# A change to a kernel

A Trainium2 kernel in raw Bass. Each change is traced through the code before it is run; then its result is given, and at the end why.

## The inputs

From the reference program:

~~~python
D_MODEL = 1024
BATCH = 1
SEQ = 512
DEPTH = 2
HEAD_DIM = 64
N_HEADS_A = 8
N_HEADS_B = 8
N_KV_HEADS_B = 2
DILATED_BRANCHES = ((128, 1), (512, 4), (2048, 16))
WINDOW_B = 128
REL_BUCKETS = 32
REL_MAX_DIST = 1024
N_REL_HEADS = N_HEADS_A + N_HEADS_B
D_ATTN_IN = (3 * N_HEADS_A + N_HEADS_B + 2 * N_KV_HEADS_B) * HEAD_DIM
D_ATTN_OUT = (N_HEADS_A + N_HEADS_B) * HEAD_DIM
RWKV_HEAD = 64
RWKV_HEADS = D_MODEL // RWKV_HEAD
DECAY_LORA = 64
AAA_LORA = 64
GATE_LORA = 128
D_FF = 4 * D_MODEL
N_ATTN_LAYERS = (DEPTH + 1) // 2
N_RWKV_LAYERS = DEPTH // 2
NORM_EPS = 1e-6
GN_EPS = 64e-5
NEG_INF = -1e30
F32 = jnp.float32
DEPTH_2 = 1
PLE_DIM = 256
S5_WIDTH = 512
S5_GROUP = 16
S5_GROUPS = S5_WIDTH // S5_GROUP
S5_STATE = 64
S5_DT_MIN = 1e-3
S5_DT_MAX = 1e-1
LRU_WIDTH = 1280
LRU_HEADS = 10
LRU_HEAD_DIM = LRU_WIDTH // LRU_HEADS
LRU_C = 8.0
CONV_WIDTH = 4
IN_COLS = 2 * S5_WIDTH + 2 * LRU_WIDTH + 2 * D_MODEL
_drawn_inputs = setup_inputs
def setup_inputs(seed=0):
    out = dict(first_inputs(seed))
    for name, value in second_inputs(seed + 1).items():
        if name != "x":
            out[name + "_2"] = value
    return out
def setup_inputs(seed=0):
    import zlib
    import numpy as np
    out = dict(_drawn_inputs(seed))
    spreads = {}
    factors = {'attn_sink': 8.0,
     'rk_gn_b': 4.613,
     'rk_w1': 5.709,
     'rk_w2': 6.013,
     's5_a_re_2': 64.0,
     's5_a_im_2': 37.576,
     's5_log_dt_2': 45.056,
     's5_b_re_2': 52.864,
     's5_b_im_2': 54.632,
     's5_c_re_2': 52.768,
     's5_c_im_2': 51.952,
     'conv_b_2': 5.697,
     'lru_b_a_2': 44.761,
     'lru_b_x_2': 8.0,
     'g_post_2': 2.849}
    for name, (base, spread) in spreads.items():
        noise = np.random.default_rng([zlib.crc32(name.encode()), seed]).standard_normal(out[name].shape)
        drawn = base * np.exp(spread * noise) if base else spread * noise
        out[name] = __import__('jax').numpy.asarray(drawn.astype(out[name].dtype))
    for name, factor in factors.items():
        out[name] = (out[name] * factor).astype(out[name].dtype)
    return out
~~~

## The kernel

This version passes the check below. Parts that the changes do not touch are left out, as marked.

~~~python
from contextlib import ExitStack
import numpy as np
import concourse.bass as bass
from concourse import mybir
P = 128
SEQ = 512
D = 1024
DT = D // P
FF = 4 * D
FT = FF // P
HEAD = 64
NORM_EPS = 1e-6
# ... lines 13 to 19 left out
CH = 64
NCH = SEQ // CH
# ... lines 22 to 118 left out
for _name, _n in [("eps", 4), ("mean", 4), ("ident", P), ("head_sum", P), ("center", CH), ("iota", SEQ), ("carry", SEQ),
                  ("eye", CH), ("incl", 2 * CH), ("strict", 2 * CH),
                  ("level", 2 * LEVELS * CH)]:
# ... lines 122 to 124 left out
def constants():
# ... lines 126 to 128 left out
    heads = np.kron(np.eye(P // HEAD), np.ones((HEAD, HEAD)))
    put("mean", np.full((P, 4), 1.0 / D))
    put("head_sum", heads)
    put("ident", np.eye(P))
    put("iota", np.broadcast_to(np.arange(SEQ, dtype=np.float32), (P, SEQ)))
    put("carry", np.broadcast_to(np.arange(SEQ) % CH != 0, (P, SEQ)))
    row, col = np.arange(CH)[:, None], np.arange(CH)[None, :]
# ... lines 136 to 142 left out
    put("eye", both(np.eye(CH)))
    put("center", both(np.eye(HEAD) - 1.0 / HEAD))
# ... lines 145 to 163 left out
def program(nc, t, out):
    ctx = ExitStack()
    with ctx:
        def sb(name, width):
            return ctx.enter_context(nc.sbuf_tensor(name, [P, width], F32))
        sems = {}
        def sem(name):
            if name not in sems:
                sems[name] = ctx.enter_context(nc.semaphore(name))
            return sems[name]
        def rounded(name, buf, width, first=0, dtype=F32R):
# ... lines 175 to 177 left out
        ring_hi = ctx.enter_context(nc.sbuf_tensor("ring_hi", [P, RING * BLOCK + CH], F32R))
        h = sb("h", DT * SEQ)
        u = sb("u", DT * PAD + CH)
# ... lines 181 to 188 left out
        arena = sb("arena", ARENA + CH)
        ps = ctx.enter_context(nc.psum_tensor("ps", [P, 8 * SEQ], F32))
# ... lines 191 to 204 left out
        def bank(b, width=SEQ):
            return ps[:, b * SEQ:b * SEQ + width]
# ... lines 207 to 218 left out
        def const(name, i=0, width=P):
            return consts[:, CONSTS[name] + i * width:CONSTS[name] + (i + 1) * width]
# ... lines 221 to 237 left out
        def of_head(a, e):
            return a[e * HEAD:(e + 1) * HEAD, :]
        def chunks(a):
            return a.rearrange("p (c s) -> p c s", c=NCH)
# ... lines 242 to 245 left out
        def parts(d):
            return ps[:, 4 * d * SEQ:(4 * d + 2) * SEQ].rearrange("p (c x s) -> p c x s", c=NCH, x=2)
        def mask(name, i):
            return const(name, i, CH).unsqueeze(1).to_broadcast([P, NCH, CH])
# ... lines 250 to 252 left out
        def derived(at, n=1):
# ... lines 254 to 288 left out
        vTr = take(DT * SEQ)
# ... lines 290 to 296 left out
        mixes = [mix_r, kTr, mix_k, mix_r, vTr, mix_k]
        mix_parts = {0: (r_mix_hi, r_mix_lo), 2: (k_mix_hi, k_mix_lo)}
        top[0] = pair0
        ring_hi_values = rounded("ring_hi_values", ring_hi, RING * BLOCK + CH, dtype=F32)
        of_u, of_ring, of_ring_hi = [[b[:, n * SEQ:(n + 1) * SEQ] for n in range(RING * BLOCK // SEQ)]
                                     for b in (u, ring, ring_hi_values)]
        over_mixes = [take(SEQ) for _ in range(2 * DT)]
        beside = [take(SEQ) for _ in range((ARENA - top[0]) // SEQ - 1)] + [spare[:, :]]
        FEATURES = ["ka", "be", "ro", "kd", "al", "g"]
        homes = [of_u + of_ring_hi[4:], of_ring_hi[0:4] + over_mixes[0:8]]
        feats = [[{name: home[6 * d + n] for n, name in enumerate(FEATURES)} for d in range(2)] for home in homes]
# ... lines 308 to 322 stand in the diff
        o_sb, dev = beside[2:4], beside[4:6]
        joined = [arena[:, pair0 + (8 + 2 * d) * SEQ:pair0 + (10 + 2 * d) * SEQ].rearrange("p (n s) -> p n s", n=2)
                  for d in range(2)]
        for d in range(2):
            R[d]["Ma"], R[d]["alT"] = over_mixes[8 + 2 * d], over_mixes[9 + 2 * d]
            R[d]["M0"], R[d]["M1"] = [over_mixes[14:16], beside[0:2]][d]
            R[d]["Q"], R[d]["step"], R[d]["S"] = R[d]["Ma"], R[d]["alT"], R[d]["T"]
        v_u = [[sq[:, e * SEQ:(e + 1) * SEQ] for e in range(2)], of_ring[2:4]]
        p_end = [[take(NCH) for _ in range(2)] for _ in range(2)]
# ... lines 332 to 336 left out
        def pair_tile(buf, n):
            return buf[:, bass.ds(n(SEQ), SEQ)]
# ... lines 339 to 373 left out
        def key_width(n):
            first, end = key_blocks(n)
            return (end - first) * P
# ... lines 377 to 394 left out
        def _(sp):
# ... lines 396 to 400 left out
            def stream(first, end):
                b = first
                while b < end:
                    step, m = None, 1
                    while b >= RING and b + RING * (m + 1) <= end:
# ... lines 406 to 492 left out
        def _(pe):
            def dense(name, rhs, steps=1, rhs_ready=None, after=None, lead=None, midway=None):
# ... lines 495 to 498 left out
                def product(i, j, x):
# ... lines 500 to 507 left out
                    if rhs_ready is not None:
# ... lines 509 to 524 left out
                def step(i):
                    first = 0
                    if lead is not None:
# ... lines 528 to 538 left out
                    for j in range(first, per):
                        bank_free(i, j)
                        for x in range(k):
                            if midway is not None and x == k // 2:
# ... lines 543 to 545 left out
                        if after is not None:
# ... lines 547 to 553 left out
            def unit_products(n):
                for _ in range(n):
                    nc.tensor.matmul(bank(4)[:, 0:P], const("ident"), const("ident"), start=True, stop=True)
# ... lines 557 to 561 left out
            def mean_columns(squares, first, last, out=bank(7)):
                for b in range(BLOCKS):
                    mm = nc.tensor.matmul(out[:, b:b + 1], squares[:, b * P:(b + 1) * P], const("mean", 0, 1),
                                          start=first and b == 0, stop=last and b == BLOCKS - 1)
                mm.then_inc(sem("sq_used"), 1)
            def spread_root(n):
                pe.wait_ge(sem("root_inverted"), n + 1)
                for b in range(BLOCKS):
                    mm = nc.tensor.matmul(spread_bank(n)[:, b * P:(b + 1) * P], root_inverse(n)[:, b:b + 1].to_broadcast([P, P]),
                                          const("ident"), start=True, stop=True)
# ... lines 572 to 623 left out
            def scores(m):
                for e in range(2):
# ... lines 626 to 629 left out
                    rows, (first, end) = slice(e * HEAD, (e + 1) * HEAD), key_blocks(n)
                    keys = (i if half == 0 else 4) * SEQ
                    at = (i + 4 * half) * SEQ + qi * P
                    nc.tensor.matmul(bank(score_bank(n), key_width(n)), qT[rows, at:at + P],
                                     kT[rows, keys + first * P:keys + end * P], start=True, stop=True
                                     ).then_inc(sem("s_ready"), 1)
            def turn(n):
# ... lines 637 to 639 left out
                for x in range(key_width(n) // P):
                    tr = nc.tensor.transpose(bank(4 + n % 2)[:, x * P:(x + 1) * P],
                                             p_sb[n % 4][:, SINK_AT + x * P:SINK_AT + (x + 1) * P], const("ident"))
                tr.then_inc(sem("pt_ready"), 1)
            def values(m):
                i, half, qi, _ = unit(2 * m)
                first, end = key_blocks(2 * m)
# ... lines 647 to 650 left out
                for x in range(first, end):
                    for e in range(2):
                        at = x * 640 + (i * P if half == 0 else 512) + e * HEAD
                        mm = nc.tensor.matmul(bank(6 + half)[e * HEAD:(e + 1) * HEAD, qi * P:(qi + 1) * P],
                                              vtok[:, at:at + HEAD],
                                              pt_sb[(2 * m + e) % 4][:, (x - first) * P:(x - first + 1) * P],
                                              start=x == first, stop=x == end - 1)
# ... lines 658 to 708 left out
            def head_norm(x):
# ... lines 710 to 712 left out
                nc.tensor.matmul(bank(4 + x % 2), const("head_sum"), sq[:, x % 2 * SEQ:(x % 2 + 1) * SEQ],
                                 start=True, stop=True).then_inc(sem("kk_summed"), 1)
            def hidden_product(n, step, d, b):
                k = 2 * step + d
                rows = slice(d * HEAD, (d + 1) * HEAD) if step < 2 else slice(0, P)
# ... lines 718 to 735 left out
            for m, (name, _) in enumerate(MIXES):
# ... lines 737 to 754 left out
            def each(out, a, b):
                for c in range(NCH):
                    for e in range(2):
                        rows, at = slice(e * HEAD, (e + 1) * HEAD), slice(c * CH, (c + 1) * CH)
                        mm = nc.tensor.matmul(out[rows, at], a[rows, at], b[rows, at], start=True, stop=True)
                return mm
            def each_turned(out, a, by="eye"):
                for c in range(NCH):
                    for e in range(2):
                        rows, at = slice(e * HEAD, (e + 1) * HEAD), slice(c * CH, (c + 1) * CH)
# ... lines 765 to 795 stand in the diff
                        rows, crossed, at = slice(e * HEAD, (e + 1) * HEAD), slice((1 - e) * HEAD, (2 - e) * HEAD), slice(c * CH, (c + 1) * CH)
                        mm = nc.tensor.matmul(columns_of_level(B[d][rows, at], l, 1 - d), R[d]["TT"][rows, at],
                                              columns_of_level(R[d]["X"][rows, at], l, 1 - d), start=True, stop=True)
                        if c == NCH - 1 and e == 1:
                            mm.then_inc(sem("dt_ready"), 1)
                        mm = nc.tensor.matmul(C[d][crossed, at], R[d]["Ma"][rows, at], v_u[0][e][rows, at], start=True, stop=True)
                mm.then_inc(sem("inner_ready"), 1)
            def stacked_half(parity, d, half):
                F = feats[parity][d]
                for c in range(4 * half, 4 * half + 4):
                    at = slice(c * CH, (c + 1) * CH)
                    for name, crossed in (("ka", False), ("be", True)):
                        for e in range(2):
# ... lines 809 to 815 stand in the diff
                for c in range(NCH):
                    for e in range(2):
                        rows, at = slice(e * HEAD, (e + 1) * HEAD), slice(c * CH, (c + 1) * CH)
                        mm = nc.tensor.matmul(columns_of_level(out[rows, at], l, h), a[rows, at],
                                              columns_of_level(b[rows, at], l, h), start=True, stop=True)
                return mm
            A, B, C, O = [[bank(4 * d + x) for d in range(2)] for x in range(4)]
            def out_variances(n):
                for d in range(2):
                    pe.wait_ge(sem("o_squared"), n(2, d + 1))
                    nc.tensor.matmul(O[d], const("head_sum"), dev[d], start=True, stop=True
                                     ).then_inc(sem("var_ready"), 1)
            def pair(parity, n, prev, nxt):
                F = feats[parity]
                def bonus_quarter(x, q):
                    at = slice(q * P, (q + 1) * P)
                    if q == 0:
                        pe.wait_ge(sem("bonus_terms"), n(2, x + 1))
                        pe.wait_ge(sem("inner_added"), n(6, 3 + x))
                    for e in range(2):
                        rows = slice(e * HEAD, (e + 1) * HEAD)
                        mm = nc.tensor.matmul(C[x][rows, at], const("head_sum")[rows, rows], F[x]["kd"][rows, at], start=True, stop=True)
                    if q == 3:
# ... lines 839 to 863 stand in the diff
                    if nxt and l == 2:
                        pe.wait_ge(sem("z_taken"), nxt(6, 2))
                        for d in range(2):
                            hidden_product(nxt, 1, d, 2)
                    for d in range(2):
                        k = 2 * (l - 1) + d
                        if l > 1:
                            pe.wait_ge(sem("t_turned"), n(8, k - 1))
                        pe.wait_ge(sem("x_taken"), n(10, k + 1))
                        if l < LEVELS - 1:
                            each_half(B[d], R[d]["TT"], R[d]["X"], l, 1 - d).then_inc(sem("dt_ready"), 1)
                        else:
                            pe.wait_ge(sem("turned"), n(4, 4))
# ... lines 877 to 883 left out
                        if prev and l == 1 and d == 1:
                            pe.wait_ge(sem("v_turned"), n(1, 1))
                            pe.wait_ge(sem("inner_taken"), n(6, 2))
                            out_variances(prev)
                        if l == 3:
# ... lines 889 to 892 left out
                            if prev:
                                pe.wait_ge(sem("deviation"), prev(2, d + 1))
                            else:
                                pe.wait_ge(sem("v_turned"), n(1, 1))
                                pe.wait_ge(sem("inner_taken"), n(6, 2))
                            stacked_half(parity, 0, d)
                        if l == 4:
                            pe.wait_ge(sem("masked_v"), n(6, 4))
                            pe.wait_ge(sem("turned"), n(4, 2))
                            stacked_half(parity, 1, d)
                if nxt:
                    pe.wait_ge(sem("turned"), n(4, 4))
# ... lines 905 to 907 left out
                def of_step(j, d):
                    c = j if d == 0 else NCH - 1 - j
                    return c, slice(c * CH, (c + 1) * CH)
                def states_added(d):
                    for j in range(NCH - 1):
                        _, at = of_step(j, d)
                        for e in range(2):
                            mm = nc.tensor.matmul(B[d][e * HEAD:(e + 1) * HEAD, at], F[d][("ka", "be")[e]][:, at], v_u[d][e][:, at],
                                                  start=j == 0, stop=True, skip_group_check=True)
                    mm.then_inc(sem("s_ready_rw"), 1)
                def own_outputs(d):
                    for j in range(NCH):
                        _, at = of_step(j, d)
                        for e in range(2):
                            nc.tensor.matmul(O[d][e * HEAD:(e + 1) * HEAD, at], v_u[d][e][:, at], R[d][("M0", "M1")[e]][:, at],
                                             start=j == 0, stop=True, skip_group_check=True)
                def state_outputs(j, d):
                    _, at = of_step(j, d)
                    for e in range(2):
                        rows = slice(e * HEAD, (e + 1) * HEAD)
                        mm = nc.tensor.matmul(O[d][rows, at], R[d]["S"][rows, at], F[d]["ro"][rows, at],
                                              start=False, stop=True, skip_group_check=True)
                    return mm
                def read_by_outputs(d):
                    for j in range(1, NCH):
                        _, at = of_step(j, d)
                        for e in range(2):
                            rows, crossed = slice(e * HEAD, (e + 1) * HEAD), slice((1 - e) * HEAD, (2 - e) * HEAD)
                            mm = nc.tensor.matmul(A[d][rows, at], R[d]["Q"][crossed, at], R[d][("M0", "M1")[e]][crossed, at],
                                                  start=True, stop=True)
                    mm.then_inc(sem("inner_ready"), 1)
                def step_matrices(d):
                    for j in range(1, NCH - 1):
                        _, at = of_step(j, d)
                        for e in range(2):
                            rows, crossed = slice(e * HEAD, (e + 1) * HEAD), slice((1 - e) * HEAD, (2 - e) * HEAD)
                            mm = nc.tensor.matmul(C[d][rows, at], R[d]["Q"][crossed, at], F[d][("ka", "be")[e]][crossed, at],
                                                  start=True, stop=True)
                    mm.then_inc(sem("inner_ready"), 1)
                for d in range(2):
                    pe.wait_ge(sem("t_updated"), n(10, 2 * (LEVELS - 2) + d + 1))
                    pe.wait_ge(sem("inner_taken"), n(6, 3 + d))
                    for j in range(NCH):
                        c, at = of_step(j, d)
                        for e in range(2):
                            crossed = slice((1 - e) * HEAD, (2 - e) * HEAD)
                            mm = nc.tensor.matmul(ps[crossed, 4 * d * SEQ + c * 2 * CH:4 * d * SEQ + (c + 1) * 2 * CH],
                                                  R[d]["T"][crossed, at], joined[d][crossed, :, at], start=True, stop=True)
                    mm.then_inc(sem("inner_ready"), 1)
                pe.wait_ge(sem("inner_taken"), n(6, 5))
# ... lines 958 to 960 left out
                pe.wait_ge(sem("inner_taken"), n(6, 6))
# ... lines 962 to 970 left out
                for j in range(1, NCH):
                    for d in range(2):
                        _, at = of_step(j, d)
                        pe.wait_ge(sem("state_ready"), n(14, 2 * (j - 1) + d + 1))
                        if j == NCH - 1:
# ... lines 976 to 978 left out
                        for e in range(2):
                            rows = slice(e * HEAD, (e + 1) * HEAD)
                            mm = nc.tensor.matmul(B[d][rows, at], R[d]["step"][rows, at], R[d]["S"][rows, at],
                                                  start=False, stop=True, skip_group_check=True)
                        mm.then_inc(sem("s_ready_rw"), 1)
                    if j == 1:
                        read_by_outputs(1)
                    for d in range(2):
                        if j == 2:
                            pe.wait_ge(sem("inner_added"), n(6, 5 + d))
                        if j > 1:
                            state_outputs(j - 1, d)
# ... lines 991 to 1001 stand in the diff
            def last_outputs(x):
                if x == OUT_SUMS_AT:
                    out_variances(last)
                pe.wait_ge(sem("y_split"), x + 1)
            dense("o", lambda x: (tile(y_hi, x), tile(y_lo, x)), lead=last_outputs, midway=summed_squares(5))
            unit_products(5)
            mean_square(5, DT - 1)
            unit_products(2)
            spread_root(5)
            unit_products(16)
            mlp(1, 6)
            def s5_in(p):
# ... lines 1014 to 1018 left out
                for x in range(2):
                    for j in (2 * p, 2 * p + 1):
                        m, rows = j // 4, slice(j % 4 * 32, j % 4 * 32 + 32)
# ... lines 1022 to 1024 left out
            def s5_out(p):
# ... lines 1026 to 1029 left out
                for n in range(4):
                    for j in (2 * p, 2 * p + 1):
                        rows = slice(j % 4 * 32, j % 4 * 32 + 32)
# ... lines 1033 to 1070 left out
        def _(act):
# ... lines 1072 to 1075 left out
            def split_high(b, i=0, step=0):
                slot = slice(b % RING * BLOCK, (b % RING + 1) * BLOCK)
# ... lines 1078 to 1086 left out
            def load_root():
                nc.scalar.activation(small[:, 56:57], const("eps", 3, 1), ACT.Sqrt)
            def root_mean(n):
# ... lines 1090 to 1092 left out
                nc.scalar.activation(root(n), bank(7)[:, 0:BLOCKS], ACT.Sqrt, bias=const("eps", 0, 1)).then_inc(sem("rms_ready"), 1)
# ... lines 1094 to 1141 left out
            for x in range(DT):
# ... lines 1143 to 1148 left out
                nc.scalar.activation(by_block(tile(qT, x))[:, :, ::-1], by_block(bank((FIRST_TILE["qk"] + x) % 2)), ACT.Copy,
                                     scale=float(HEAD) ** -0.5).then_inc(y_taken, 1)
# ... lines 1151 to 1156 left out
            def exponent(n):
                i, half, qi, e = unit(n)
                r, w = n % 4, key_width(n)
                if half == 0:
                    act.wait_ge(sem("s_biased"), n + 1)
                    lowest, at = small[:, r:r + 1], slice(SINK_AT, SINK_AT + w)
                else:
                    act.wait_ge(sem("max_ready"), i * 8 + n % 8 + 1)
                    act.wait_ge(sem("sink_placed"), 4 * (i + 1))
                    lowest, at = small[:, 4 + r:5 + r], slice(SINK_AT - 1, SINK_AT + w)
# ... lines 1167 to 1170 left out
            def turned(n):
# ... lines 1172 to 1180 left out
            for n in range(UNITS):
                exponent(n)
                if n >= 2:
                    turned(n - 2)
                if n % 8 == 4 and n >= 8:
                    output_high(n // 8 - 1)
            turned(UNITS - 2)
            turned(UNITS - 1)
# ... lines 1189 to 1204 left out
            def mlp(n, first_norm):
# ... lines 1206 to 1218 left out
                for half, part in enumerate("ab"):
# ... lines 1220 to 1281 left out
            def take_split(name, dst, after, beside=None, early=0):
# ... lines 1283 to 1286 left out
                for x in range(DT):
                    if wide <= x < DT - AHEAD:
                        split_high(b0 + x + AHEAD)
                    if after is not None and x >= DT - AHEAD:
                        split_high(FIRST_BLOCK[after] + x + AHEAD - DT)
                    take_tile(name, x, tile(dst, x))
                    if beside is not None:
# ... lines 1294 to 1312 left out
            def feature(n, F, step, d, b=3):
# ... lines 1314 to 1318 left out
                elif step == 1:
                    nc.scalar.activation(F[d]["be"], z, ACT.Sigmoid, bias=pair_col("a0", n, d)
# ... lines 1321 to 1323 left out
            def features(n, F, step, b=3):
                for d in range(2):
                    feature(n, F, step, d, b)
            def decays(n, F, d):
                act.wait_ge(sem("decay_scanned"), n(2, d + 1))
                nc.scalar.activation(F[d]["ka"], F[d]["ro"], ACT.Exp, scale=DECAY).then_inc(sem("decays_ready"), 1)
                act.wait_ge(sem("decays_ready"), n(4, 2 * d + 1))
                nc.scalar.activation(F[d]["ro"], F[d]["ro"], ACT.Exp, scale=-DECAY).then_inc(sem("decays_ready"), 1)
            def take_value(x):
                take_tile("rv", x, tile(vTr, x))
# ... lines 1334 to 1372 left out
            features(first, feats[0], 0)
            features(first, feats[0], 1)
            take_value(6)
            for d in range(2):
                decays(first, feats[0], d)
            features(first, feats[0], 2)
            take_value(7)
            def taken(dst, src, name):
                nc.scalar.activation(dst, src, ACT.Copy).then_inc(sem(name), 1)
            def out_logs(n):
                for d in range(2):
                    act.wait_ge(sem("var_ready"), n(2, d + 1))
                    nc.scalar.activation(dev[d], bank(4 * d + 3), ACT.Ln, scale=1.0 / HEAD, bias=const("eps", 1, 1)
                                         ).then_inc(sem("deviation"), 1)
            def out_inverses(n):
                for d in range(2):
                    act.wait_ge(sem("deviation"), n(2, d + 1))
                    nc.scalar.activation(dev[d], dev[d], ACT.Exp, scale=-0.5).then_inc(sem("deviation_inverse"), 1)
            def y_high(n):
                act.wait_ge(sem("pair_done"), n(1, 1))
                nc.scalar.activation(pair_tile(y_hi, n), pair_tile(rT, n), ACT.Copy).then_inc(sem("y_high"), 1)
            def out_squares(n):
                for d in range(2):
                    act.wait_ge(sem("o_copied"), n(2, d + 1))
# ... lines 1397 to 1410 stand in the diff
                        half, made = [columns_of_level(a, l, 1 - d) for a in (R[d]["X"], bank(4 * d))]
                        taken(half, made, "x_taken")
                    if prev and l == 1:
                        out_squares(prev)
                    if nxt and l == 1:
                        nc.scalar.preload_act_table_set("sigmoid_and_others")
                    if nxt and l <= 2:
                        features(nxt, G, l - 1, 2)
                    if prev and l == 2:
                        nc.scalar.preload_act_table_set("natural_log_exp_and_others")
                        out_logs(prev)
                    if prev and l == 3:
                        out_inverses(prev)
                    if nxt and l == 3:
# ... lines 1425 to 1431 stand in the diff
                for d in range(2):
                    act.wait_ge(sem("inner_ready"), n(8, 1 + d))
                    taken(R[d]["Ma"], bank(4 * d + 2), "inner_taken")
                if nxt:
                    for d in range(2):
                        if prev:
                            act.wait_ge(sem("dir_gated"), prev(2, d + 1))
                        feature(nxt, G, 2, d, 3)
                act.wait_ge(sem("inner_ready"), n(8, 3))
                taken(chunks(R[0]["Q"]), parts(0)[:, :, 1, :], "inner_taken")
                for e in range(2):
                    ins = nc.scalar.activation(of_head(chunks(v_u[0][e]), 1 - e), of_head(parts(0), 1 - e)[:, :, 0, :], ACT.Copy)
                ins.then_inc(sem("inner_taken"), 1)
                for j in range(NCH - 1):
                    for d in range(2):
                        c = j if d == 0 else NCH - 1 - j
                        to = c + 1 if d == 0 else c - 1
                        act.wait_ge(sem("s_ready_rw"), n(14, 2 * j + d + 1))
                        if j == 0:
                            act.wait_ge(sem("p_end_ready"), n(2, d + 1))
                        nc.scalar.activation(R[d]["S"][:, to * CH:(to + 1) * CH], bank(4 * d + 1)[:, c * CH:(c + 1) * CH], ACT.Identity,
                                             scale=p_end[parity][d][:, c:c + 1]).then_inc(sem("state_ready"), 1)
                    if nxt and j == 0:
# ... lines 1455 to 1463 stand in the diff
                    act.wait_ge(sem("pair_done"), n(1))
                for d in range(2):
                    act.wait_ge(sem("o_ready_rw"), n(2, d + 1))
                    taken(o_sb[d], bank(4 * d + 3), "o_copied")
            over_pairs(pair)
            nc.scalar.preload_act_table_set("natural_log_exp_and_others")
            out_squares(last)
            out_logs(last)
            out_inverses(last)
# ... lines 1473 to 1480 left out
            for n, (name, x) in enumerate(IN_TILES):
# ... lines 1482 to 1515 left out
            def decay_rates(first, end):
                for x in range(first, end):
# ... lines 1518 to 1575 left out
        def _(dve):
# ... lines 1577 to 1592 left out
            def pre_norm(n, g, split=None, u_hi=None):
                inverse_root(n)
                dve.wait_ge(sem("rstd_ready"), n + 1)
                for x in range(DT + 2):
                    if x < DT:
                        scaled(g, x, tile(h, x), u_tile(x))
                    if split is not None and x >= 2:
# ... lines 1600 to 1611 left out
            def crossed(n, x):
# ... lines 1613 to 1645 left out
            def split_low(name, x):
                b = FIRST_BLOCK[name] + x
                slot = slice(b % RING * BLOCK, (b % RING + 1) * BLOCK)
# ... lines 1649 to 1652 left out
            def post_norm(n, g, buf=wbuf, split=None):
                inverse_root(n)
                dve.wait_ge(sem("rstd_ready"), n + 1)
                for x in range(DT + 2):
# ... lines 1657 to 1662 left out
                    if split is not None and x >= 2:
# ... lines 1664 to 1692 left out
            for half in range(2):
                at = slice(half * SEQ, (half + 1) * SEQ)
# ... lines 1695 to 1766 left out
            def weights(n):
                r, at = n % 4, slice(SINK_AT, SINK_AT + key_width(n))
# ... lines 1769 to 1787 left out
            def phase(j):
# ... lines 1789 to 1791 left out
                iota = const("iota", 0, SEQ)
# ... lines 1793 to 1798 left out
            def mlp(n, first_norm):
                def evacuate(part, j, i=0):
                    t0, done = FIRST_TILE[f"up{n}{part}"], n * FT + "ab".index(part) * FT // 2
# ... lines 1802 to 1804 left out
                def middle(part, j, i=0):
                    t0, done = FIRST_TILE[f"up{n}{part}"], n * FT + "ab".index(part) * FT // 2
# ... lines 1807 to 1811 left out
                for half, part in enumerate("ab"):
# ... lines 1813 to 1836 left out
                for x in range(DT):
# ... lines 1838 to 1841 left out
                    crossed(first_norm + 1, x)
# ... lines 1843 to 1877 left out
            for m, (_, c) in enumerate(MIXES):
                if m == 0:
                    continue
                for x in range(DT + 1 + 2 * (m == 2)):
# ... lines 1882 to 1889 left out
                    if m == 2 and x in (0, 3, 7, DT + 2):
                        split_low("k", (0, 3, 7, DT + 2).index(x))
# ... lines 1892 to 1904 left out
            def ends(a, d):
                return chunks(a)[:, :, CH - 1] if d == 0 else chunks(a)[:, :, 0]
            def decay_sums(n, F, d):
                r = F[d]
                dve.wait_ge(sem("z_taken"), n(6, 1 + d))
                src, dst = (r["ka"], r["ro"]) if d == 0 else (r["ka"][:, ::-1], r["ro"][:, ::-1])
                V_.tensor_tensor_scan(dst, const("carry", 0, SEQ), src, 0.0, ALU.mult, ALU.add
                                      ).then_inc(sem("decay_scanned"), 1)
            def kd_factor(n, F, d):
                dve.wait_ge(sem("z_taken"), n(6, 3 + d))
                TS(F[d]["kd"], F[d]["be"], pair_col("k_a", n), der[:, bass.ds(n(1, OMKA), 1)], ALU.mult, ALU.add
                   ).then_inc(sem("kd_factor"), 1)
            def decayed_kk(n, F, ends_at, d):
                r = F[d]
                to, at, first = [(slice(1, CH), slice(0, CH - 1), 0), (slice(0, CH - 1), slice(1, CH), CH - 1)][d]
                al, by = chunks(r["al"]), chunks(pair_tile(kk, n))
                dve.wait_ge(sem("decays_ready"), n(4, 2 * (d + 1)))
                V_.tensor_copy(ends_at[d], ends(r["ro"], d)).then_inc(sem("p_end_ready"), 1)
                STT(out=al[:, :, to], in0=chunks(r["ro"])[:, :, at], scalar=-1.0, in1=by[:, :, to],
                    op0=ALU.mult, op1=ALU.mult)
                TS(al[:, :, first], by[:, :, first], -1.0, None, ALU.mult).then_inc(sem("al_ready"), 1)
            def decayed_r(n, F, d):
                dve.wait_ge(sem("p_end_ready"), n(2, d + 1))
                dve.wait_ge(sem("al_ready"), n(2, d + 1))
                TT(F[d]["ro"], F[d]["ro"], pair_tile(rT, n), ALU.mult).then_inc(sem("features_v"), 1)
            def bonus_terms(n, F, d):
                r = F[d]
                dve.wait_ge(sem("features_p"), n(2, d + 1))
# ... lines 1933 to 1939 stand in the diff
                        dve.wait_ge(sem("turned"), n(4, 2 * d + 1))
                    TT(by_banks(R[d][name]), of_stacked(e, 0), incl, ALU.mult).then_inc(sem("masked_v"), 1)
            def out_bonus(n, F, d):
                dve.wait_ge(sem("bonus_ready"), n(2, d + 1))
                TT(F[d]["al"], pair_tile(vTr, n), bank(4 * d + 2), ALU.mult).then_inc(sem("bonus_done"), 1)
            def out_scaled(n, d):
                dve.wait_ge(sem("deviation_inverse"), n(2, d + 1))
                TT(o_sb[d], o_sb[d], dev[d], ALU.mult).then_inc(sem("o_scaled"), 1)
            def out_with_bonus(n, F, d):
                dve.wait_ge(sem("o_scaled"), n(2, d + 1))
                dve.wait_ge(sem("bonus_done"), n(2, d + 1))
                STT(out=o_sb[d], in0=o_sb[d], scalar=pair_col("gn_w", n), in1=F[d]["al"], op0=ALU.mult, op1=ALU.add
# ... lines 1952 to 1954 left out
                STT(out=o_sb[d], in0=o_sb[d], scalar=pair_col("gn_b", n), in1=F[d]["g"], op0=ALU.add, op1=ALU.mult
                    ).then_inc(sem("dir_gated"), 1)
            def out_summed(n):
                dve.wait_ge(sem("dir_gated"), n(2, 2))
                TT(pair_tile(rT, n), o_sb[0], o_sb[1], ALU.add).then_inc(sem("pair_done"), 1)
            def y_low(n):
                dve.wait_ge(sem("y_high"), n(1, 1))
                TT(pair_tile(y_lo, n), pair_tile(rT, n), pair_tile(y_hi, n).bitcast(F32), ALU.subtract
                   ).then_inc(sem("y_split"), 1)
# ... lines 1964 to 1979 stand in the diff
                for l in range(1, LEVELS):
                    for d in range(2):
                        k = 2 * (l - 1) + d
                        dve.wait_ge(sem("dt_ready"), n(10, k + 1))
                        old, new, own = [columns_in_chunks(a, l, 1 - d) for a in
                                         (chunks(R[d]["T"]), chunks(bank(4 * d + 1)), mask("level", (1 - d) * LEVELS + l))]
                        V_.copy_predicated(old, own.bitcast(mybir.dt.int32), new).then_inc(sem("t_updated"), 1)
                        if l < LEVELS - 1:
                            dve.wait_ge(sem("t_updated"), n(10, k + 1))
                            V_.transpose(R[d]["TT"], R[d]["T"]).then_inc(sem("t_turned"), 1)
# ... lines 1990 to 2001 left out
                        if prev and (l, d) == (4, 1):
                            for x in range(2):
                                out_scaled(prev, x)
                            for x in range(2):
                                out_with_bonus(prev, G, x)
# ... lines 2007 to 2009 left out
                        if prev and l == 5:
                            out_gated(prev, G, d)
                dve.wait_ge(sem("inner_ready"), n(8, 4))
                V_.tensor_copy(chunks(R[1]["Q"]), parts(1)[:, :, 1, :]).then_inc(sem("inner_added"), 1)
                for e in range(2):
                    ins = V_.tensor_copy(of_head(chunks(v_u[1][e]), 1 - e), of_head(parts(1), 1 - e)[:, :, 0, :])
                ins.then_inc(sem("inner_added"), 1)
                eye = const("eye", 0, CH).unsqueeze(1).to_broadcast([P, NCH - 2, CH])
                for d in range(2):
                    dve.wait_ge(sem("inner_ready"), n(8, 5 + d))
                    TT(chunks(R[d]["step"])[:, 1:NCH - 1], chunks(bank(4 * d + 2))[:, 1:NCH - 1], eye, ALU.add
                       ).then_inc(sem("inner_added"), 1)
                for d in range(2):
                    dve.wait_ge(sem("inner_ready"), n(8, 7 + d))
                    used = slice(1, NCH) if d == 0 else slice(0, NCH - 1)
                    ro = chunks(F[d]["ro"])[:, used]
                    TT(ro, ro, chunks(bank(4 * d))[:, used], ALU.add).then_inc(sem("inner_added"), 1)
                if prev:
                    out_summed(prev)
                if nxt:
                    decayed_kk(nxt, G, p_end[1 - parity], 0)
                    decayed_r(nxt, G, 0)
                out_bonus(n, F, 0)
                if nxt:
                    decayed_kk(nxt, G, p_end[1 - parity], 1)
                    decayed_r(nxt, G, 1)
                out_bonus(n, F, 1)
                if prev:
                    y_low(prev)
            first, last = (lambda per, c=0: c), (lambda per, c=0: (DT - 1) * per + c)
            for d in range(2):
                decay_sums(first, feats[0], d)
            for d in range(2):
                kd_factor(first, feats[0], d)
            for d in range(2):
                decayed_kk(first, feats[0], p_end[0], d)
            for d in range(2):
                decayed_r(first, feats[0], d)
            over_pairs(pair)
            final = feats[(DT - 1) % 2]
# ... lines 2050 to 2094 left out
            def s5_state(j):
# ... lines 2096 to 2099 left out
                lo, hi = slice(0, SEQ), slice(SEQ, 2 * SEQ)
                drive = ps[:, (2 + 2 * (j % 2)) * SEQ:(4 + 2 * (j % 2)) * SEQ]
# ... lines 2102 to 2195 left out
        def _(pool):
# ... lines 2197 to 2200 left out
            def split_low(b, i=0, step=0):
                slot = slice(b % RING * BLOCK, (b % RING + 1) * BLOCK)
# ... lines 2203 to 2208 left out
            def split_stream(first, end):
                assert (end - first) % RING == 0
                with pool.Fori(0, (end - first) // RING) as i:
# ... lines 2212 to 2229 left out
            def features(n, F, d):
                r = F[d]
                pool.wait_ge(sem("kd_factor"), n(2, d + 1))
                G.tensor_tensor(r["kd"], r["kd"], pair_tile(kTr, n), ALU.mult).then_inc(sem("kd_ready"), 1)
                G.tensor_tensor(r["be"], r["be"], pair_tile(kk, n), ALU.mult).then_inc(sem("rate_kk"), 1)
                pool.wait_ge(sem("decays_ready"), n(4, 2 * (d + 1)))
                pool.wait_ge(sem("rate_kk"), n(2, d + 1))
                G.tensor_tensor(r["be"], r["be"], r["ka"], ALU.mult).then_inc(sem("be_ready"), 1)
# ... lines 2238 to 2240 left out
            def units(d):
                eye = const("eye", 0, CH).unsqueeze(1).to_broadcast([P, NCH, CH])
                G.tensor_copy(chunks(R[d]["TT"]), eye).then_inc(sem("tt_filled"), 1)
            def pair(parity, n, prev, nxt):
# ... lines 2245 to 2248 left out
                if nxt:
                    features(nxt, feats[1 - parity], 0)
# ... lines 2251 to 2253 left out
                    features(nxt, feats[1 - parity], 1)
            pool.wait_ge(sem("more_consts_loaded"), 16)
            for eye in eyes:
                G.tensor_copy(eye, const("eye", 0, CH)).then_inc(sem("pads_zeroed"), 1)
            first = lambda per, c=0: c
            pool.wait_ge(sem("kk_ready"), DT)
            features(first, feats[0], 0)
            features(first, feats[0], 1)
# ... lines 2262 to 2299 left out
def lay_out(**inputs):
# ... lines 2301 to 2303 left out
    na = 8 * HEAD
    order = np.concatenate([np.arange(HEAD) + HEAD * hd for pair in range(4) for hd in (pair, pair + 4)])
# ... lines 2306 to 2308 left out
    both = lambda w: np.concatenate([w[0, 0], w[0, 1]], axis=1)
# ... lines 2310 to 2320 left out
    for n in range(2):
        for part, at in (("a", slice(0, half)), ("b", slice(half, FF))):
# ... lines 2323 to 2332 left out
    for d in range(2):
        half = slice(64 * d, 64 * d + 64)
# ... lines 2335 to 2352 left out
    for g in range(S5G):
        j, n, rows = g // 2, S5N * (g % 2), g * 16 % P
        for x, (b, c) in enumerate([("s5_b_re_2", "s5_c_re_2"), ("s5_b_im_2", "s5_c_im_2")]):
# ... lines 2356 to 2371 left out
~~~

## The check

Each version is built for the chip and then run in the instruction-level simulator with its race detector on. The run must end, and the outputs must be finite and agree with the reference within bounds. A version can fail by a data race, a semaphore race, a deadlock, NaN or inf, wrong values, a read of memory that it has not written, or a refusal by the build. The simulator fills memory that was never written with NaN and refuses most reads of bytes that still belong to an earlier tile. The race detector takes semaphore waits and drains, with what follows from them, as order. Queue order serves between TensorE's matmuls and transposes, except in the row-tile case below; on another engine it does not order a compute instruction's write after an earlier compute instruction's read, whatever the distance. It also counts as data races, when nothing orders them, two engines on one PSUM bank and 32-partition quadrant, reads included; two matmuls from different row tiles of one tiling mode into one bank and quadrant; and two Pool instructions in which different Q7 cores both read or both write the same 16 partitions, the cores being counted from each operand's start partition. A wait on an engine's compute instruction covers its earlier compute instructions. Most reads of SBUF or PSUM bytes last written under another tensor's name are refused, padding included.

## Change 1, to the kernel above

~~~diff
--- before.py
+++ after.py
@@ -308,15 +308,17 @@
         of_windows = [[(name, begin + n * SEQ) for n in range(8)] for name, begin in (("u", 0), ("ring_hi", 0), ("arena", pair0))]
         windows = {"u": (u, DT * PAD + CH), "ring_hi": (ring_hi_values, RING * BLOCK + CH), "arena": (arena, ARENA + CH)}
         eyes = [buf[:, width - CH:width] for buf, width in windows.values()]
-        ro_windows = [[home[6 * d + FEATURES.index("ro")] for d in range(2)]
-                      for home in (of_windows[0] + of_windows[1][4:], of_windows[1][0:4] + of_windows[2])]
-        def ro_and_eye(parity, d, rows, at):
-            name, first = ro_windows[parity][d]
+        feature_windows = [[{name: home[6 * d + n] for n, name in enumerate(FEATURES)} for d in range(2)]
+                           for home in (of_windows[0] + of_windows[1][4:], of_windows[1][0:4] + of_windows[2])]
+        def beside_eye(feature, parity, d, rows, at):
+            name, first = feature_windows[parity][d][feature]
             buf, width = windows[name]
             first += at.start
             return bass.AP(buf, rows.start * width + first, [[width, HEAD], [width - CH - first, 2], [1, CH]])
         def of_stacked(e, x):
             return ps[:, (4 * e + 2) * SEQ:(4 * e + 4) * SEQ].rearrange("p (g c x s) -> p g c x s", g=2, c=4, x=2)[:, :, :, x, :]
+        def of_scored(d, x):
+            return ps[:, 4 * d * SEQ:(4 * d + 2) * SEQ].rearrange("p (c x s) -> p c x s", x=2, s=CH)[:, :, x, :]
         def by_banks(a):
             return a.rearrange("p (g c s) -> p g c s", g=2, c=4)
         R = [{"T": over_mixes[12 + d], "L": of_ring[4 + d], "X": of_ring[6 + d], "TT": of_ring[d]} for d in range(2)]
@@ -765,31 +767,23 @@
                         mm = nc.tensor.matmul(out[rows, at], a[rows, at], const(by, 0, CH)[rows, :],
                                               start=True, stop=True)
                 return mm
-            def each_scored(d, F):
+            def joint_scores(parity, d, v=None):
+                F = feats[parity][d]
                 for c in range(NCH):
                     for e in range(2):
                         rows, crossed, at = slice(e * HEAD, (e + 1) * HEAD), slice((1 - e) * HEAD, (2 - e) * HEAD), slice(c * CH, (c + 1) * CH)
-                        chain = nc.tensor.matmul(B[d][crossed, at], F["al"][rows, at], F["be"][rows, at], start=True, stop=True)
+                        first = 4 * d * SEQ + c * 2 * CH
+                        chain = nc.tensor.matmul(ps[crossed, first:first + 2 * CH], F["al"][rows, at],
+                                                 beside_eye("be", parity, d, rows, at), start=True, stop=True)
                         if c == NCH - 1 and e == 1:
                             chain.then_inc(sem("scores_ready"), 1)
                         direct = nc.tensor.matmul(C[d][rows, at], F["ka"][rows, at], F["al"][rows, at], start=True, stop=True)
-                direct.then_inc(sem("scores_ready"), 1)
-            def turned_al(F, first, end):
-                for c in range(first, end):
-                    for e in range(2):
-                        rows, crossed, at = slice(e * HEAD, (e + 1) * HEAD), slice((1 - e) * HEAD, (2 - e) * HEAD), slice(c * CH, (c + 1) * CH)
-                        mm = nc.tensor.matmul(A[0][crossed, at], F["al"][rows, at], const("eye", 0, CH)[rows, :], start=True, stop=True)
-                if end == NCH:
-                    mm.then_inc(sem("scores_ready"), 1)
-            def turned_al_and_v(F, v):
-                for c in range(NCH):
-                    for e in range(2):
-                        rows, crossed, at = slice(e * HEAD, (e + 1) * HEAD), slice((1 - e) * HEAD, (2 - e) * HEAD), slice(c * CH, (c + 1) * CH)
-                        mm = nc.tensor.matmul(O[0][rows, at], v[rows, at], const("center", 0, CH)[rows, :], start=True, stop=True)
                         if c == NCH - 1 and e == 1:
-                            mm.then_inc(sem("scores_ready"), 1)
-                        mm = nc.tensor.matmul(O[1][crossed, at], F["al"][rows, at], const("eye", 0, CH)[rows, :], start=True, stop=True)
-                mm.then_inc(sem("scores_ready"), 1)
+                            direct.then_inc(sem("scores_ready"), 1)
+                        if v is not None:
+                            turned = nc.tensor.matmul(O[0][rows, at], v[rows, at], const("center", 0, CH)[rows, :], start=True, stop=True)
+                if v is not None:
+                    turned.then_inc(sem("scores_ready"), 1)
             def last_half(d, l):
                 for c in range(NCH):
                     for e in range(2):
@@ -809,7 +803,7 @@
                             rows, to = slice(e * HEAD, (e + 1) * HEAD), 1 - e if crossed else e
                             first = (4 * e + 2 + half) * SEQ + c % 4 * 2 * CH
                             mm = nc.tensor.matmul(ps[to * HEAD:(to + 1) * HEAD, first:first + 2 * CH], F[name][rows, at],
-                                                  ro_and_eye(parity, d, rows, at), start=True, stop=True)
+                                                  beside_eye("ro", parity, d, rows, at), start=True, stop=True)
                 if half:
                     mm.then_inc(sem("scores_ready"), 1)
             def each_half(out, a, b, l, h):
@@ -839,25 +833,21 @@
                         mm.then_inc(sem("bonus_ready"), 1)
                 if not prev:
                     pe.wait_ge(sem("z_taken"), n(6, 6))
-                    pe.wait_ge(sem("al_ready"), n(2, 1))
-                    turned_al(F[0], 0, NCH)
                 for d in range(2):
                     if prev:
                         pe.wait_ge(sem("bonus_done"), prev(2, d + 1))
+                    if prev and d == 1:
+                        pe.wait_ge(sem("o_copied"), prev(2, 1))
                     pe.wait_ge(sem("features_v"), n(2, d + 1))
                     pe.wait_ge(sem("features_p"), n(2, d + 1))
-                    each_scored(d, F[d])
-                if prev:
-                    pe.wait_ge(sem("o_copied"), prev(2, 2))
-                turned_al_and_v(F[1], pair_tile(vTr, n))
+                    joint_scores(parity, d, pair_tile(vTr, n) if d == 1 else None)
                 for l in range(1, LEVELS):
                     for d in range(2):
                         k = 2 * (l - 1) + d
                         if l == 1:
                             pe.wait_ge(sem("l_copied"), n(2, d + 1))
                             pe.wait_ge(sem("t_started"), n(2, d + 1))
-                            if d == 0:
-                                pe.wait_ge(sem("inner_taken"), n(6, 1))
+                            pe.wait_ge(sem("inner_taken"), n(6, d + 1))
                         else:
                             pe.wait_ge(sem("t_updated"), n(10, k - 1))
                         each(A[d], R[d]["L"], R[d]["T"]).then_inc(sem("x_ready"), 1)
@@ -991,11 +981,6 @@
                     if j < 5:
                         bonus_quarter((j - 1) // 2, 2 * ((j - 1) % 2))
                         bonus_quarter((j - 1) // 2, 2 * ((j - 1) % 2) + 1)
-                    if nxt and j == 5:
-                        pe.wait_ge(sem("al_ready"), nxt(2, 1))
-                        turned_al(feats[1 - parity][0], 0, 3)
-                    if nxt and j == 6:
-                        turned_al(feats[1 - parity][0], 3, NCH)
                 for d in range(2):
                     state_outputs(NCH - 1, d).then_inc(sem("o_ready_rw"), 1)
             over_pairs(pair)
@@ -1397,14 +1382,13 @@
                     nc.scalar.activation(dev[d], o_sb[d], ACT.Square).then_inc(sem("o_squared"), 1)
             def pair(parity, n, prev, nxt):
                 F, G = feats[parity], feats[1 - parity]
-                if not prev:
-                    act.wait_ge(sem("scores_ready"), n(9, 1))
-                    taken(R[0]["alT"], bank(0), "inner_taken")
+                act.wait_ge(sem("tt_started"), n(2, 1))
+                taken(chunks(R[0]["L"]), of_scored(0, 0), "l_copied")
                 for d in range(2):
-                    act.wait_ge(sem("tt_started"), n(2, d + 1))
-                    taken(R[d]["L"], bank(4 * d + 1), "l_copied")
-                act.wait_ge(sem("scores_ready"), n(9, 7))
-                taken(R[1]["alT"], bank(7), "inner_taken")
+                    act.wait_ge(sem("scores_ready"), n(7, 2 * d + 1))
+                    taken(chunks(R[d]["alT"]), of_scored(d, 1), "inner_taken")
+                act.wait_ge(sem("tt_started"), n(2, 2))
+                taken(chunks(R[1]["L"]), of_scored(1, 0), "l_copied")
                 for l in range(1, LEVELS):
                     for d in range(2):
                         act.wait_ge(sem("x_ready"), n(10, 2 * (l - 1) + d + 1))
@@ -1425,7 +1409,7 @@
                         decays(nxt, G, 0)
                     if l in (3, 4):
                         d = l - 3
-                        act.wait_ge(sem("scores_ready"), n(9, 8 + d))
+                        act.wait_ge(sem("scores_ready"), n(7, 6 + d))
                         taken(by_banks(F[d]["be"]), of_stacked(1, 1), "turned")
                         act.wait_ge(sem("masked_v"), n(6, 3 + 2 * d))
                         taken(by_banks(F[d]["ka"]), of_stacked(0, 1), "turned")
@@ -1455,9 +1439,6 @@
                         decays(nxt, G, 1)
                     if prev and j == 3:
                         y_high(prev)
-                    if nxt and j == NCH - 2:
-                        act.wait_ge(sem("scores_ready"), nxt(9, 1))
-                        taken(R[0]["alT"], bank(0), "inner_taken")
                     if not nxt and j in (4, 5):
                         split_high(FIRST_BLOCK["o"] + j - 4)
                 if prev:
@@ -1933,7 +1914,7 @@
                 STT(out=r["kd"], in0=r["kd"], scalar=pair_col("r_k", n), in1=pair_tile(rT, n), op0=ALU.mult,
                     op1=ALU.mult).then_inc(sem("bonus_terms"), 1)
             def masked_outputs(n, d):
-                dve.wait_ge(sem("scores_ready"), n(9, 8 + d))
+                dve.wait_ge(sem("scores_ready"), n(7, 6 + d))
                 incl = const("incl", d, CH).unsqueeze(1).unsqueeze(1).to_broadcast([P, 2, 4, CH])
                 for e, name in enumerate(("M0", "M1")):
                     if e == 1:
@@ -1964,16 +1945,16 @@
             def pair(parity, n, prev, nxt):
                 F, G = feats[parity], feats[1 - parity]
                 for d in range(2):
-                    dve.wait_ge(sem("scores_ready"), n(9, 2 * d + 2))
+                    dve.wait_ge(sem("scores_ready"), n(7, 2 * d + 1))
                     dve.wait_ge(sem("tt_filled"), n(2, d + 1))
                     V_.copy_predicated(chunks(R[d]["TT"]), mask("level", d * LEVELS).bitcast(mybir.dt.int32),
-                                       chunks(bank(4 * d + 1))).then_inc(sem("tt_started"), 1)
+                                       of_scored(d, 0)).then_inc(sem("tt_started"), 1)
                     dve.wait_ge(sem("tt_started"), n(2, d + 1))
                     V_.transpose(R[d]["T"], R[d]["TT"]).then_inc(sem("t_started"), 1)
                 for d in range(2):
-                    dve.wait_ge(sem("scores_ready"), n(9, 2 * d + 3))
+                    dve.wait_ge(sem("scores_ready"), n(7, 2 * d + 2))
                     TT(chunks(R[d]["Ma"]), chunks(bank(4 * d + 2)), mask("strict", d), ALU.mult).then_inc(sem("masked_v"), 1)
-                dve.wait_ge(sem("scores_ready"), n(9, 6))
+                dve.wait_ge(sem("scores_ready"), n(7, 5))
                 for e in range(2):
                     ins = V_.tensor_copy(of_head(v_u[0][e], e), of_head(bank(3), e))
                 ins.then_inc(sem("v_turned"), 1)
~~~

### Trace

1. Hunks in order.
- Setup: `ro_windows` becomes `feature_windows`, `ro_and_eye` becomes `beside_eye(feature, ...)`, and `of_scored(d, x)` is a new view of banks 4d and 4d+1.
- PE helpers: `each_scored`, `turned_al` and `turned_al_and_v` go. `joint_scores` writes banks 4d, 4d+1 and 4d+2, plus bank 3 for v.
- `stacked_half`: the call is renamed.
- PE `pair`: the first `al_ready` wait goes, the `o_copied` wait drops from 2 to 1, and `inner_taken` is waited at d+1.
- PE state loop: the early `turned_al` for the next pair goes.
- ACT `pair`: the order of the `alT` and `L` copies changes, and counts go from 9 to 7.
- ACT `l in (3, 4)`: the threshold becomes n(7, 6 + d).
- ACT state loop: the early `alT` copy goes.
- DVE `masked_outputs` and `pair`: new thresholds, and `of_scored(d, 0)` is the source.

2. Do the windows name the same bytes as the features? "be" is index 1 of FEATURES.
- Parity 0: d=0 gives home[1] = u at 512, and d=1 gives home[7] = u at 3584.
- Parity 1: d=0 gives ring_hi at 512. d=1 gives home[7] = over_mixes[3], which is arena pair0+1536; `of_windows[2][3]` is the same.
- The AP has two blocks of 64, at `first` and at width-CH, where `eyes` lies. Both are on the same 64 partitions, and dim 0 steps one row (`width`), which is legal.

3. Who writes the eye before its new, earlier first read? Pool runs `G.tensor_copy(eye, ...)` before `features(first, ...)`. PE waits `features_p` before `joint_scores`. That increment stands in unprinted lines, but bonus_terms also waits on it after Pool features, and a wait on an engine's compute instruction covers its earlier compute instructions. The removed first `al_ready` wait is covered too: `decayed_r` waits `al_ready` before incrementing `features_v`.

4. Output shape: for chunk c the columns are 4d*512 + c*128 .. +128. Trips c=0, 3, 4, 7 give offsets 0, 384, 512, 896, so none crosses a bank. In each block the first 64 columns hold al.T @ be and the next 64 hold al.T. `of_scored` has shape [P, 8, 64] with x selecting the half, which fits `chunks(R[d]["L"])`. The outputs for e=0 and e=1 lie on different 64-partition halves, so the row tiles do not meet in one quadrant.

5. Count of `scores_ready`. d=0: chain 1, direct 2. d=1: chain 3, direct 4, turned v 5. `stacked_half` with half=1: 6 and 7. The total is 7. DVE waits 1, 3 for chains, 2, 4 for direct, 5 for v and 6, 7 for stacked. ACT waits 1, 3 and 6, 7. All of these agree.

6. Count of `inner_taken`: alT0, alT1, Ma0, Ma1, Q, v_u make 6 per pair. PE at l=1 waits d+1, so A[d] is overwritten only after alT[d] was read. `l_copied` d+1 and `t_started` d+1 cover the other two readers of banks 4d and 4d+1.

7. May banks 0 and 1 of the next pair be written early? Bank 0 was read by DVE's `TT(ro, ro, chunks(bank(4 * d))...)`, which precedes `decayed_r(nxt, G, 0)` and its `features_v`. Bank 1 was read by ACT's state copies; for the last one, PE waits `state_ready` through count 14 unless unprinted lines say otherwise, since the final `state_outputs` needs it. Bank 3 is written in the d=1 call after `o_copied` prev(2, 1). Bank 7 is no longer written here, so the dropped second count is harmless at this point.

8. Which engines read banks 4d and 4d+1 after the chain? DVE's `copy_predicated(... of_scored(d, 0))`, ACT's `taken(chunks(R[d]["L"]), of_scored(d, 0))` and ACT's `taken(chunks(R[d]["alT"]), of_scored(d, 1))`. Both x halves interleave within the same two banks, so all three share bank and quadrant.
- d=0: ACT first runs `act.wait_ge(sem("tt_started"), n(2, 1))`, which DVE's d=0 predicated copy increments. Both ACT reads come after it, so this one is ordered.
- d=1: ACT's alT copy sits in the loop behind only `act.wait_ge(sem("scores_ready"), n(7, 3))`. The wait on `tt_started` n(2, 2) stands after the loop. DVE's d=1 predicated copy waits on `scores_ready` n(7, 3) and `tt_filled` n(2, 2).
So both engines are released by the same PE increment onto banks 4 and 5, on all 128 partitions.

9. Could something else order that pair? From DVE to ACT: the last DVE increment ACT has waited on is `tt_started` 1, an earlier instruction than the d=1 copy. From ACT to DVE: DVE waits on neither `inner_taken` nor `l_copied` before its d=1 copy. Through Pool: `tt_filled` 2 could carry ACT's progress only if Pool waited on this pair's alT1 copy, and the lines around `units` are left out. In the passing code that copy stood behind `tt_started` 2, itself behind `tt_filled` 2, so such a wait would have deadlocked there. That route is closed. PE cannot carry it either: both d=1 reads need only its chain increment, and PE's next `inner_taken` wait comes later.

10. Is a read against a read a fault? The Trainium skill's PSUM page states that ScalarE and VectorE on one bank and quadrant at once raise PSUM_COLLISION, reads included, and the check counts this as a data race. The old code read alT for d=1 from bank 7, which DVE's predicated copy never touched; moving it into bank 4/5 made the `tt_started` wait necessary.

11. Remaining places: alT0 and L0 writes follow PE's last use of step/S of the previous pair through `scores_ready` 1. No cyclic wait shows: ACT's L1 needs `tt_started` 2, which DVE reaches after `scores_ready` 3 without ACT's help. Values trace as before.

12. Forecast: the first fault is the unordered ACT alT read and DVE predicated read on banks 4 and 5, present from the first pair on every schedule as missing order. No build refusal, deadlock or wrong count was found ahead of it.

Verdict before the run: it fails with a data race (chance of passing: 4 in 100).

### Result

The version failed with a data race.

~~~text
PsumBankConflict: PSUM bank conflict (core 0): DVE READ(ps) and the earlier Activation READ(ps) both use PSUM bank 4, partitions 0-31, and nothing orders them: the earlier instruction is Activation instruction #530 and engine DVE is only synchronized with Activation instructions through #527.
Prior Instruction I-16217 : ACT Activation wait:S[scores_ready]>=3 out=[dt.float32@arena_set+24832:[[30864, 128], [1, 512]]] in=[dt.float32@ps_set+2112:[[4096, 128], [128, 8], [1, 64]], 0, 1, 0] func=ActivationFunctionType.Copy  update:S[inner_taken]++1
Current Instruction I-19800 : DVE CopyPredicated wait:S[tt_filled]>=2 out=[dt.float32@ring_set+512:[[4096, 128], [1, 512]]] in=[dt.int32@consts_set+2056:[[2440, 128], [0, 8], [1, 64]], dt.float32@ps_set+2048:[[4096, 128], [128, 8], [1, 64]]]  update:S[tt_started]++1
~~~

## Trying a fix

Steps 8 to 10 already found this fault. Activation I-16217 is the `alT` read for d=1 behind `scores_ready`>=3; DVE I-19800 is the predicated copy behind `tt_filled`>=2. They meet in bank 4, partitions 0-31, and the first also misses `tt_started` 2.

~~~diff
--- before.py
+++ after.py
@@ -1387,6 +1387,6 @@
                 for d in range(2):
                     act.wait_ge(sem("scores_ready"), n(7, 2 * d + 1))
+                    act.wait_ge(sem("tt_started"), n(2, d + 1))
                     taken(chunks(R[d]["alT"]), of_scored(d, 1), "inner_taken")
-                act.wait_ge(sem("tt_started"), n(2, 2))
                 taken(chunks(R[1]["L"]), of_scored(1, 0), "l_copied")
                 for l in range(1, LEVELS):
~~~

Both ACT reads of banks 4 and 5 now follow DVE's d=1 predicated copy, and PE overwrites the banks only after `inner_taken` 2 and `l_copied` 2. No count changes. DVE reaches `tt_started` 2 without the `alT` copy for d=1, and the L copy for d=1 already needed that wait, so no cycle is expected. What remains is a second fault that this one hid, likely in left-out lines or in a later pair's bank reuse. Chance of passing: 87 in 100.

The patched version passed the check.

The run confirms that, in the simulator (not on a chip), the moved wait orders both of ACT's d=1 reads after DVE's predicated copy, with no deadlock or further race. It cures the fault and keeps the joint scores. Only the overlap of the `alT` copy for d=1 with that DVE copy is given up, and that overlap was itself the fault. The `scores_ready` wait kept in the loop is implied by `tt_started` and adds nothing. The printed lines show no other place to mend.

## Why change 1 failed

The rule is the check's and the Trainium skill's PSUM page's: two engines may not use one bank and quadrant unordered, reads included. Before the change, `taken(R[1]["alT"], bank(7), "inner_taken")` read a bank that DVE's predicated copy never touched, and the L copy stood behind `tt_started`.

A chip would be harmed whenever the reads overlap: the PSUM page reports the collision error and wrong data even for a ScalarE read against a VectorE read (not run on a chip here).

The trace in hindsight. Steps 8 to 10 decided it: step 8 found both d=1 reads released by one PE increment, step 9 closed the routes that could order them, and step 10 supplied the read-against-read rule. Recounted: `scores_ready` makes 7 per pair, `inner_taken` 6, the last PE wait on `state_ready` is 14, and the "be" windows of parity 0 are 512 and 3584 in `u`.

Step 9 inferred an unseen Pool stretch from the old order, and the message, which leaves nothing ordering the pair, agrees with it. Step 3 rested partly on the left-out `features_p` increment. The patched version keeps that line and passed, which settles that doubt for the check. The reserve in step 7 about bank 1 was not needed, since the wait through count 14 stands in the printed loop over `j`.

To carry over. When two results are packed into alternate columns of the same PSUM banks, list every engine that accesses either half and find the wait that orders each pair of accesses by different engines to one bank and quadrant, for each `d` separately; disjoint columns and a shared producer semaphore do not order them.
